# A change to a kernel

A Trainium2 kernel in raw Bass for eight cores. Each change is traced through the code before it is run; then its result is given, and at the end why.

## The inputs

From the reference program:

~~~python
D_MODEL = 1024
BATCH = 1
SEQ = 1024
DEPTH = 1
MIX_WIDTH = D_MODEL
GLA_WIDTH = MIX_WIDTH // 2
GLA_HEADS = 4
GLA_DV = GLA_WIDTH // GLA_HEADS
GLA_DK = GLA_DV // 2
GLA_GATE_RANK = 16
GLA_GATE_NORMALIZER = 16.0
GLA_CHUNK = 64
SB_WIDTH = MIX_WIDTH - GLA_WIDTH
SB_HEAD_DIM = 64
SB_HEADS = SB_WIDTH // SB_HEAD_DIM
SB_BLOCK = 128
MEM_LEN = 256
MEM_HEADS = 4
MEM_HEAD_DIM = D_MODEL // MEM_HEADS
D_FF = -(-8 * D_MODEL // (3 * 256)) * 256
RMS_EPS = 1e-6
GLA_QK_W = GLA_HEADS * GLA_DK
GLA_V_W = GLA_HEADS * GLA_DV
IN_SIZES = (GLA_QK_W, GLA_QK_W, GLA_V_W, GLA_V_W, GLA_GATE_RANK, SB_WIDTH, SB_WIDTH, SB_WIDTH)
D_IN = sum(IN_SIZES)
kernel_name = "hybrid_gla_stickbreaking_memxattn_swiglu"
_drawn_inputs = setup_inputs
def setup_inputs(seed: int = 0) -> dict:
    key = jax.random.key(seed)
    ks = jax.random.split(key, 24)
    f32 = jnp.float32
    def w(k, shape, fan_in):
        return jax.random.normal(k, (DEPTH,) + shape, f32) * (fan_in ** -0.5)
    def gain(k, n):
        return 1.0 + 0.01 * jax.random.normal(k, (DEPTH, n), f32)
    return {
        "x": jax.random.normal(ks[0], (BATCH, SEQ, D_MODEL), f32),
        "mem": jax.random.normal(ks[1], (BATCH, MEM_LEN, D_MODEL), f32),
        "mix_norm_w": gain(ks[2], D_MODEL),
        "w_in": w(ks[3], (D_MODEL, D_IN), D_MODEL),
        "w_gk_up": w(ks[4], (GLA_GATE_RANK, GLA_QK_W), GLA_GATE_RANK),
        "b_gk": 0.1 * jax.random.normal(ks[5], (DEPTH, GLA_QK_W), f32),
        "gla_norm_w": gain(ks[6], GLA_DV),
        "sb_norm_w": gain(ks[7], SB_HEAD_DIM),
        "w_out": w(ks[8], (MIX_WIDTH, D_MODEL), MIX_WIDTH),
        "xattn_norm_w": gain(ks[9], D_MODEL),
        "mem_norm_w": gain(ks[10], D_MODEL),
        "w_mq": w(ks[11], (D_MODEL, D_MODEL), D_MODEL),
        "w_mkv": w(ks[12], (D_MODEL, 2 * D_MODEL), D_MODEL),
        "mq_norm_w": gain(ks[13], MEM_HEAD_DIM),
        "mk_norm_w": gain(ks[14], MEM_HEAD_DIM),
        "w_mo": w(ks[15], (D_MODEL, D_MODEL), D_MODEL),
        "ffn_norm_w": gain(ks[16], D_MODEL),
        "w_gate_up": w(ks[17], (D_MODEL, 2 * D_FF), D_MODEL),
        "w_down": w(ks[18], (D_FF, D_MODEL), D_FF),
    }
def setup_inputs(seed=0):
    import zlib
    import numpy as np
    out = dict(_drawn_inputs(seed))
    spreads = {}
    factors = {'mix_norm_w': 4.708,
     'b_gk': 3.433,
     'gla_norm_w': 8.0,
     'sb_norm_w': 8.0,
     'xattn_norm_w': 8.0,
     'mem_norm_w': 8.0,
     'mq_norm_w': 8.0,
     'mk_norm_w': 8.0,
     'ffn_norm_w': 8.0}
    for name, (base, spread) in spreads.items():
        noise = np.random.default_rng([zlib.crc32(name.encode()), seed]).standard_normal(out[name].shape)
        drawn = base * np.exp(spread * noise) if base else spread * noise
        out[name] = __import__('jax').numpy.asarray(drawn.astype(out[name].dtype))
    for name, factor in factors.items():
        out[name] = (out[name] * factor).astype(out[name].dtype)
    return out
~~~

## The kernel

This version passes the check below. Parts that the changes do not touch are left out, as marked.

~~~python
from contextlib import ExitStack
import concourse.bass as bass
from concourse import mybir
ACT = mybir.ActivationFunctionType
ALU = mybir.AluOpType
AX = mybir.AxisListType
F32 = mybir.dt.float32
F32R = mybir.dt.float32r
BF16 = mybir.dt.bfloat16
CORES = 8
P = 128
SEQ = 1024
D = 1024
KT = D // P
TT = SEQ // P
HALF = 512
# ... lines 17 to 19 left out
GH, GDK, GDV, RANK = 4, 64, 128, 16
# ... lines 21 to 28 left out
PRIOR = SEQ - P
# ... lines 30 to 33 left out
PANELS = [("vs", 4), ("gg", 4), ("qs", 4), ("qg", 2), ("vg", 4), ("ks", 4), ("mk0", 4), ("mk1", 4), ("mv0", 4),
# ... lines 35 to 46 left out
FIRST, PIECES = piece_table()
COUNT = dict(PANELS)
def piece_of(name, j):
    if name in ("gu0", "gu1"):
        return FIRST["gu0"] + j // 2 * 4 + (name == "gu1") * 2 + j % 2
    return FIRST[name] + j
def released(p):
    return (FIRST["vg"] - 1, 1, p) if p < FIRST["vs"] + 4 else (p, 0, p)
def slots(n, extensions, only):
    free = [((-1, 0, -1), s) for s in range(n)]
    for after, more in extensions:
# ... lines 58 to 61 left out
        before, s = min(f for f in free if f[1] not in only or p in only[f[1]])
# ... lines 63 to 66 left out
KEYS_DONE = FIRST["ks"] + 3
EXT = [(KEYS_DONE, 6, 4), (FIRST["wo0"], 6, 2), (FIRST["mq0"], 2, 0), (FIRST["mo0"], 4, 4)]
WO0, WO = range(FIRST["wo0"], FIRST["wo0"] + 4), range(FIRST["wo0"], FIRST["wo1"] + 4)
MO = range(FIRST["mo0"], FIRST["mo1"] + 4)
RAW_AT = [0 + 4 * s for s in range(9)] + [120, 124, 92, 192, 104, 108] + [68 + 4 * s for s in range(4)] + [144, 188] + [148 + 4 * s for s in range(6)]
HI_AT = [36 + 4 * s for s in range(8)] + [128, 200.125, 96, 100] + [84, 88] + [96, 100, 132, 136]
RAW_SLOT = slots(9, [(a, r) for a, r, _ in EXT], {13: WO0, 14: WO0, 19: MO, 20: MO})
HI_SLOT = slots(8, [(a, h) for a, _, h in EXT], {10: WO, 11: WO})
def split_engines():
    hi, lo = [], []
    for name, count in PANELS:
        for j in range(count):
            hi.append("dve" if name == "mv0" and j < 2 or name == "vs" and j >= 2 else "act")
            lo.append("dve")
    return hi, lo
HI_ON, LO_ON = split_engines()
HI_COUNT = [HI_ON[:p + 1].count(HI_ON[p]) for p in range(PIECES)]
# ... lines 84 to 90 stand in the diff
for _g in range(8):
    GROUPS.append((f"ks{_g}", (2, 3, 0, 4, 2, 3, 0, 1)[_g]))
    if _g == 2:
        GROUPS.append(("S", 1))
    if _g == 4:
        GROUPS += [("ga0", 5), ("ga1", 6)]
    if _g == 5:
        GROUPS += [("go0", 7), ("go1", 4)]
GROUPS += [(f"z{u}", (2, 0)[u % 2]) for u in range(UNITS)] + [(f"aT{u}", 3 + u % 2) for u in range(UNITS)]
GROUPS += [("o0", 1), ("o1", 5), ("osum0", 2)]
GROUPS += [(f"mem{g}", 6 + g % 2) for g in range(6)]
GROUPS += [("mixT0", 0), ("osum1", 0), ("wo0", 2), ("wo1", 3), ("x2T0", 0), ("kh0", 6), ("kh1", 7), ("kh2", 4), ("kh3", 5),
           ("x2T1", 1), ("mq0", 2), ("mq1", 3), ("qT0", 6), ("mem6", 4), ("qT1", 7), ("sc0", 0), ("sc1", 1), ("mem7", 5),
           ("pT0", 2), ("pT1", 3), ("ov0", 6), ("ov1", 7), ("mo0", 2), ("mo1", 3), ("x3T0", 0), ("x3T1", 1)]
GROUPS += [(f"gu{c}", 4 + c % 3) for c in range(NCH)] + [(f"hT{c}", c % 2) for c in range(NCH)] + [("dn0", 2), ("dn1", 3)]
def bank_table():
    table, had = {}, [0] * 8
    for name, bank in GROUPS:
# ... lines 109 to 112 left out
def last_uses():
    ends = {"vs": f"vs{TT - 1}", "vg": "S", "ks": "ks7", "mk0": "mem1", "mk1": "mem3", "mv0": "mem5", "mv1": "mem7"}
    group, count, n = {}, {}, 0
    order = sorted((piece_of(name, j), name, j) for name, pieces in PANELS for j in range(pieces))
# ... lines 117 to 125 left out
class Steps:
    def __init__(self, eng, sem):
        self.eng, self.sem, self.done = eng, sem, 0
    def mark(self, ins):
        ins.then_inc(self.sem, 1)
        self.done += 1
        return self.done
    def settle(self, upto=None):
        self.eng.wait_ge(self.sem, upto or self.done)
def build(nc, io):
    with ExitStack() as ctx:
        BASE = 16512
        def at(name, kb, shape, dt=F32):
            return nc.alloc_sbuf_tensor_at(name, shape, dt, offset=BASE + int(kb * 1024))
        def sem(name):
            return ctx.enter_context(nc.semaphore(name))
# ... lines 142 to 145 left out
        xhi = at("xhi", X, [P, KT, SEQ], F32R)
        xraw = at("xraw", X + 32, [P, KT, SEQ])
        xlo = at("xlo", X + 32, [P, KT, SEQ], F32R)
# ... lines 149 to 152 left out
        ks = at("ks", XN, [P, 4, SEQ])
        G = 148
        kgt = at("kgt", G, [P, TT, 256])
        pre = at("pre", G + 8, [P, 2, SEQ])
        gt = at("gt", G + 16, [P, 2, SEQ])
# ... lines 158 to 160 left out
        lrt = at("lrt", G + 20, [3 * RANK, SEQ], F32R)
# ... lines 162 to 165 left out
        yhi = at("yhi", G + 16, [P, KT, 256], F32R)
        negm = at("negm", G + 8, [P, P])
        kx = at("kx", G + 16, [P, 2, NSUB, P])
        gsq = at("gsq", G + 16, [P, GH, GDV])
        qx = at("qx", G + 20, [P, 3, 2, P])
        at_sb = at("at_sb", G + 8, [P, 2, 2, P])
        mraw = at("mraw", G + 8, [P, KT, MEM])
        mlo = at("mlo", G + 8, [P, KT, MEM], F32R)
        mhi = at("mhi", G + 16, [P, KT, MEM], F32R)
        kraw = at("kraw", G, [P, 2, D])
        V = 172
        vs = at("vs", V, [P, TT, 512])
# ... lines 178 to 184 stand in the diff
        prob = at("prob", V + 12, [P, 4, MEM])
        qsT = at("qsT", 188, [P, 4, P])
        osq = at("osq", 196, [P, 4 * P])
        ors = at("ors", 198, [P, 4 * P])
        gout = at("gout", 190, [P, 512])
        vgo = at("vgo", 192, [P, 512])
        qgT = at("qgT", 194, [P, 2, P])
        qtok = at("qtok", 195, [P, 768])
        kgT = at("kgT", 197, [P, 2, P])
        wgu = at("wgu", 195, [3 * RANK, 256])
        wgu_split = at("wgu_split", 196, [3 * RANK, 256], F32R)
        state = at("state", 198, [P, 2, P])
        csum = at("csum", 199, [P, 2, P + 1])
        rb = at("rb", 200.125, [P, SEQ])
# ... lines 199 to 202 left out
        att = [at(f"att{i}", X + 2 * i, [P, HALF]) for i in range(4)]
        brk = [at(f"brk{i}", X + 8 + 2 * i, [P, HALF]) for i in range(2)]
        stick = [at(f"stick{i}", X + 12 + 4 * i, [P, SEQ]) for i in range(2)]
# ... lines 206 to 213 left out
        C = 204.125
        ident = at("ident", C, [P, P])
        ones = at("ones", C + 0.5, [P, P])
        gmask = at("gmask", C + 1, [P, P])
        ident_b = at("ident_b", C + 1.5, [P, P], BF16)
        negm_b = at("negm_b", C + 1.75, [P, P], BF16)
        wcols = at("wcols", C + 2, [P, WC_N])
        small = at("small", C + 2.1875, [P, 192])
        ssq, lnv, rstd, rstd8 = small[:, 0:10], small[:, 10:20], small[:, 20:30], small[:, 30:31]
        gss, gln, grs = small[:, 32:36], small[:, 36:40], small[:, 40:44]
        kss, kln, krs = small[:, 44:52], small[:, 52:60], small[:, 60:68]
        x2s, x2ln, r2, r2sq = small[:, 92:95], small[:, 95:96], small[:, 96:97], small[:, 97:98]
        qss, qln, rq, mx, nb, den, rden = (small[:, 100 + 4 * i:104 + 4 * i] for i in range(7))
# ... lines 227 to 232 stand in the diff
        bank_full = [sem(f"bank_full{b}") for b in range(8)]
        bank_free = [sem(f"bank_free{b}") for b in range(8)]
        raw_landed = [sem(f"raw_landed{s}") for s in range(len(RAW_AT))]
        hi_made = {e: sem(f"hi_made_{e}") for e in ("act", "dve")}
        lo_made = {e: sem(f"lo_made_{e}") for e in ("dve",)}
        w_used = sem("w_used")
        wcols_landed, wgu_landed, mem_landed = sem("wcols_landed"), sem("wgu_landed"), sem("mem_landed")
        xres_landed, out_landed = sem("xres_landed"), sem("out_landed")
        kgw_landed = [sem(f"kgw_landed{k}") for k in range(KT)]
        x_landed = [sem(f"x_landed{k}") for k in range(KT + 1)]
        xn_landed = [sem(f"xn_landed{s}") for s in range(4)]
# ... lines 244 to 250 stand in the diff
        gx_ready, ge_ready, gm_ready, gr_ready = (sem(n) for n in ("gx_ready", "ge_ready", "gm_ready", "gr_ready"))
        mem_hi, mem_lo, kcomb_ready, kr_ready, kn_ready = (sem(n) for n in ("mem_hi", "mem_lo", "kcomb_ready", "kr_ready", "kn_ready"))
        sb_brk, sb_att, sb_av = sem("sb_brk"), sem("sb_att"), sem("sb_av")
        blocks_ready, o_sq, o_r, o_hi, o_lo = (sem(n) for n in ("blocks_ready", "o_sq", "o_r", "o_hi", "o_lo"))
        hT_hi, hT_lo = sem("hT_hi"), sem("hT_lo")
        x2_sq, x2_ss, r2_ready = sem("x2_sq"), sem("x2_ss"), sem("r2_ready")
        q_sq, rq_arg, rq_ln, rq_ready, nb_ready, p_ready = (sem(n) for n in ("q_sq", "rq_arg", "rq_ln", "rq_ready", "nb_ready", "p_ready"))
        x3_sq, x3_ss, r3_ready = sem("x3_sq"), sem("x3_ss"), sem("r3_ready")
        f_gate, f_hi, out_ready = sem("f_gate"), sem("f_hi"), sem("out_ready")
        act_step, dve_step, pool_step = sem("act_step"), sem("dve_step"), sem("pool_step")
        def wait_full(eng, name):
            b, n = BANK[name]
            eng.wait_ge(bank_full[b], n + 1)
        def wait_evacuated(eng, name):
            b, n = BANK[name]
            eng.wait_ge(bank_free[b], n + 1)
        def wait_bank(eng, name):
            b, n = BANK[name]
            if n:
                eng.wait_ge(bank_free[b], n)
        def full(name):
            return bank_full[BANK[name][0]]
        def freed(name):
            return bank_free[BANK[name][0]]
# ... lines 275 to 297 left out
        def column_parts(k):
            return [slice(0, HALF), slice(HALF, SEQ)] if k == 0 else [slice(0, SEQ)]
        block = ctx.enter_context(nc.Block())
        @block.sync
        def _(sp):
            def piece(p):
                s, before = RAW_SLOT[p]
                if before >= 0:
                    wait_used(sp, before)
                sp.dma_start(raw[s][:], io["weights"][p]).then_inc(raw_landed[s], 16)
            def pieces(a, b):
                for p in range(a, b):
                    piece(p)
            def tile(n, src):
                if n >= 4:
                    sp.wait_ge(xn_squared, n - 3)
                sp.dma_start(xn[n % 4][:], src).then_inc(xn_landed[n % 4], 16)
            def earlier_tile(t):
                if t < 2:
                    sp.wait_ge(xn_squared, TT + 1 + t)
                else:
                    sp.wait_ge(xn_used, t - 1)
                sp.dma_start(xn[t % 2][:], io["x_n"][t + 1]).then_inc(xn_landed[t % 2], 16)
            for k in range(KT):
                for n, c in enumerate(column_parts(k)):
                    sp.dma_start(xraw[:, k, c], io["x_t"][k][:, c]).then_inc(x_landed[k + KT * n], 16)
                    if n == 0:
                        if k == 0:
                            sp.dma_start(wcols[:], io["wcols"]).then_inc(wcols_landed, 16)
                        sp.dma_start(kgraw[:, k, :], io["w_kg"][:, k, :]).then_inc(kgw_landed[k], 16)
            sp.dma_start(wgu[:], io["w_gk_up3"]).then_inc(wgu_landed, 16)
# ... lines 329 to 335 stand in the diff
            for t in range(2):
                earlier_tile(t)
            pieces(FIRST["ks"], FIRST["ks"] + 4)
            for t in range(2, TT - 1):
                earlier_tile(t)
            pieces(FIRST["mk0"], FIRST["mk1"])
            wait_full(sp, "go1")
            sp.dma_start(mraw[:], io["mem_t"]).then_inc(mem_landed, 16)
            early = [p for p in range(FIRST["mq0"], FIRST["mq1"]) if RAW_SLOT[p][1] <= FIRST["mv0"] + 1]
            pieces(FIRST["mk1"], FIRST["mq0"] + len(early))
            wait_full(sp, "o1")
            sp.dma_start(xres[:], io["x_n"][0]).then_inc(xres_landed, 16)
            pieces(FIRST["mq0"] + len(early), PIECES)
            for i, (_, a, b) in enumerate(OUT_PARTS):
                sp.wait_ge(out_ready, i + 1)
                sp.dma_start(io["out"][:, a:b], xres[:, a:b]).then_inc(out_landed, 16)
            sp.wait_ge(out_landed, 16 * len(OUT_PARTS))
        @block.gpsimd
        def _(pool):
            st = Steps(pool, pool_step)
            pool.memset(ones[:], 1.0).then_inc(ones_ready, 1)
            for t, v in ((ident, 0.0), (gmask, 1.0), (negm, MASKED)):
                st.mark(pool.memset(t[:], v))
            st.settle()
            def select(t, op, fill):
                return pool.affine_select(out=t[:], in_=t[:], compare_op=op, fill=fill, base=0, pattern=[[-1, P]],
                                          channel_multiplier=1)
            st.mark(select(ident, ALU.not_equal, 1.0))
            st.mark(select(gmask, ALU.is_ge, 0.0))
            st.mark(select(negm, ALU.is_ge, 0.0))
# ... lines 366 to 372 stand in the diff
        def _(pe):
            def three(dst, s_hi, s_lo, m_hi, m_lo, first, last):
                pe.matmul(dst, s_hi, m_hi, start=first, stop=False, skip_group_check=True)
                pe.matmul(dst, s_lo, m_hi, start=False, stop=False, skip_group_check=True)
                return pe.matmul(dst, s_hi, m_lo, start=False, stop=last, skip_group_check=True)
            def split_ready(p):
                pe.wait_ge(hi_made[HI_ON[p]], HI_COUNT[p])
                pe.wait_ge(lo_made[LO_ON[p]], LO_COUNT[p])
            def panel_k(name, k, per):
                p, w = piece_of(name, k // per), 1024 // per
                c = slice((k % per) * w, (k % per + 1) * w)
                return p, w_hi_of(p)[:, c], w_lo_of(p)[:, c]
            def token_group(name, group, dst, s_hi, s_lo, per=2, wait_k=None, last_use=True, ks_=range(KT)):
                for k in ks_:
# ... lines 387 to 392 left out
                        wait_k(k)
                    ins = three(dst, s_hi(k), s_lo(k), m_hi, m_lo, k == 0, k == KT - 1)
                    if k == KT - 1:
                        ins.then_inc(full(group), 1)
                    elif last_use and k % per == per - 1:
                        ins.then_inc(w_used, 1)
            def transposes(group, srcs, wait=True):
                if wait:
                    wait_bank(pe, group)
                for j, src in enumerate(srcs):
                    n = src.shape[0]
                    ins = pe.transpose(bank(group)[0:src.shape[1], j * P:j * P + n], src, ident[0:n, 0:n])
# ... lines 405 to 411 stand in the diff
                if last:
                    ins.then_inc(full(f"kg{t}"), 1)
            def key_products(k, tiles, part):
                pe.wait_ge(x_hi, part + 1)
                pe.wait_ge(kgw_hi, k + 1)
                for t in tiles:
                    key_product(k, t, xhi, kghi, first=k == 0)
                pe.wait_ge(kgw_lo, k + 1)
                for t in tiles:
                    key_product(k, t, xhi, kglo)
                pe.wait_ge(x_lo, part + 1)
                for t in tiles:
# ... lines 424 to 436 left out
                key_product(k, t, xlo, kghi, last=True)
            def own(name, group, per=2, width=512, ks_=range(KT), last_use=True):
                token_group(name, group, bank(group)[:, 0:width], lambda k: xhi[:, k, 0:P], lambda k: xlo[:, k, 0:P], per, ks_=ks_,
                            last_use=last_use)
            def value_products(t):
                tk = slice(t * P, (t + 1) * P)
                token_group("vs", f"vs{t}", bank(f"vs{t}"), lambda k: xhi[:, k, tk], lambda k: xlo[:, k, tk], last_use=t == TT - 1)
            def ranks_turned():
                pe.wait_ge(consts_ready, 1)
                pe.wait_ge(lr3_ready, 1)
                for hf in range(2):
                    wait_bank(pe, f"lrT{hf}")
# ... lines 449 to 461 stand in the diff
                for f in range(2):
                    for hf in range(2):
                        g = f"gate{f}{hf}"
                        wait_evacuated(pe, f"lrT{hf}")
                        wait_bank(pe, g)
                        pe.matmul(bank(g), wgu_split[:, f * P:(f + 1) * P], lrt[:, hf * HALF:(hf + 1) * HALF], start=True,
                                  stop=True).then_inc(full(g), 1)
            def decays_turned():
                pe.wait_ge(decay_ready, 1)
                for b in range(4):
                    transposes(f"kT{b}", [gt[:, pr, t * P:(t + 1) * P] for t in range(2 * b, min(2 * b + 2, TT - 1)) for pr in range(2)])
            value_products(0)
# ... lines 474 to 480 stand in the diff
            value_products(4)
            value_products(5)
            decays_turned()
            own("qs", "qs")
            value_products(6)
            own("qg", "qg", 4, 256)
            value_products(7)
            wait_evacuated(pe, "qs")
            transposes("qsT", [qtok[:, j * P:(j + 1) * P] for j in range(4)])
            wait_evacuated(pe, "qg")
            pe.wait_ge(own_keys, 1)
            transposes("qgT", [qtok[:, 512 + j * P:512 + (j + 1) * P] for j in range(2)] + [kgt[:, 0, j * P:(j + 1) * P] for j in range(2)])
            own("vg", "vg", last_use=False)
            def key_group(g, ks_=range(KT)):
                f, hf = g // 2, g % 2
                for k in ks_:
# ... lines 497 to 501 left out
                    c, fc = slice(hf * HALF, (hf + 1) * HALF), slice(f * P, (f + 1) * P)
# ... lines 503 to 505 left out
                    if k == KT - 1:
                        ins.then_inc(full(f"ks{g}"), 1)
            for t in range(TT - 1):
# ... lines 509 to 515 left out
                for k in range(KT):
# ... lines 517 to 521 left out
                    if t == TT - 2 and k % 2:
                        ins.then_inc(full(y), 1)
# ... lines 524 to 527 left out
            for k in range(KT):
# ... lines 529 to 535 left out
                if k == KT - 1:
                    ins.then_inc(full("S"), 1)
                elif k % 2:
                    ins.then_inc(w_used, 1)
            def gla_scores(a, b):
                for n in range(a, b):
# ... lines 542 to 547 left out
                    for r in range(2):
# ... lines 549 to 551 left out
                        if n == 2 * NSUB - 1:
                            ins.then_inc(full(f"ga{r}"), 1)
            def gla_outputs():
# ... lines 555 to 566 left out
                for pr in range(2):
                    for r in range(2):
                        rows = slice(64 * r, 64 * r + 64)
                        ins = pe.matmul(dst(r, pr), qx[rows, 1, pr, :], state[rows, pr, :], start=False, stop=True, skip_group_check=True)
                        if pr == 1:
                            ins.then_inc(full(f"go{r}"), 1)
# ... lines 573 to 579 left out
            def scores(d):
                pr, hf = d // 2, d % 2
                units, c = (2 * d, 2 * d + 1), slice(hf * HALF, (hf + 1) * HALF)
# ... lines 583 to 587 left out
                for r, u in enumerate(units):
                    rows = slice(SBD * r, SBD * r + SBD)
                    ins = pe.matmul(bank(f"z{u}"), qsT[rows, pr, :], ks[rows, pr, c], start=True, stop=hf == 1, skip_group_check=True)
                    if hf == 1:
                        ins.then_inc(full(f"z{u}"), 1)
                if hf == 0:
                    for u in units:
                        pe.matmul(bank(f"z{u}")[:, 0:P], ident_b[:], negm_b[:], start=False, stop=True,
                                  skip_group_check=True).then_inc(full(f"z{u}"), 1)
# ... lines 597 to 600 left out
            def values(d):
                pr, hf = d // 2, d % 2
# ... lines 603 to 610 left out
                for j in range(4):
                    for r in range(2):
                        h = 2 * pr + r
                        ins = pe.matmul(bank(o)[SBD * r:SBD * r + SBD, pr % 2 * P:(pr % 2 + 1) * P],
                                        vs[:, 4 * hf + j, h * SBD:(h + 1) * SBD], attT[r][:, j, :], start=d % 4 == 0 and j == 0,
                                        stop=hf == 1 and j == 3, skip_group_check=True)
                ins.then_inc(full(o) if d % 4 == 3 else sb_av, 1)
            def output_sums(n):
# ... lines 619 to 621 left out
                pe.matmul(bank(f"osum{n}")[:, 0:2 * P], ones[:], osq[:, 2 * P * n:2 * P * (n + 1)], start=True,
                          stop=True).then_inc(full(f"osum{n}"), 1)
# ... lines 624 to 690 left out
            for n in range(2):
# ... lines 692 to 699 left out
                ins.then_inc(full(f"sc{n}"), 1)
# ... lines 701 to 704 left out
            for n in range(2):
# ... lines 706 to 713 left out
                ins.then_inc(full(f"ov{n}"), 1)
# ... lines 715 to 719 left out
            def down(c):
# ... lines 721 to 723 left out
                for f, n in [(f, n) for n in range(2) for f in range(2)] if last else [(f, n) for f in range(2) for n in range(2)]:
# ... lines 725 to 728 left out
                    cc = slice(n * HALF, (n + 1) * HALF)
                    ins = three(bank(f"dn{n}"), hidhi[c % 2][:, f, :], hidlo[c % 2][:, f, :], w_hi_of(p)[:, cc], w_lo_of(p)[:, cc],
                                c == 0 and f == 0, last and f == 1)
                    if last and f == 1:
                        ins.then_inc(full(f"dn{n}"), 1)
# ... lines 734 to 748 left out
        def _(act):
# ... lines 750 to 777 left out
            for t in range(1, TT, 2):
                wait_full(act, f"kg{t}")
                act.activation(lr[:, t, :], bank(f"kg{t}")[:, 256:KG], ACT.Copy)
                act.activation(kgt[:, t, :], bank(f"kg{t}")[:, 0:256], ACT.Copy).then_inc(freed(f"kg{t}"), 1)
            squares(0, TT)
            act.wait_ge(xn_squared, TT)
            inverse_root(rstd[:, 0:TT], lnv[:, 0:TT], ssq[:, 0:TT], 1.0 / D, rstd_ready)
            def value_tile(t):
                wait_full(act, f"vs{t}")
                act.activation(vs[:, t, :], bank(f"vs{t}"), ACT.Identity, scale=rstd[:, t:t + 1]).then_inc(freed(f"vs{t}"), 1)
            act.wait_ge(rstd_ready, 1)
            value_tile(0)
            value_tile(1)
            high("gg", 0, 2)
# ... lines 792 to 800 stand in the diff
                    wait_full(act, g)
                    act.activation(pre[:, f, hf * HALF:(hf + 1) * HALF], bank(g), ACT.Identity,
                                   bias=wcols[:, WC_BGK + f:WC_BGK + f + 1]).then_inc(freed(g), 1)
            for f in range(2):
                for hf in range(2):
                    wait_evacuated(act, f"gate{f}{hf}")
            st.mark(act.activation(gt[:], pre[:], ACT.Abs))
            st.settle()
            st.mark(act.activation(gt[:], gt[:], ACT.Exp, scale=-1.0))
            high("gg", 2)
            st.settle()
            act.activation(gt[:], gt[:], ACT.Ln, bias=1.0).then_inc(log_ready, 1)
            value_tile(2)
            value_tile(3)
            high("qs", 0, 2)
            act.wait_ge(sums_ready, 1)
            act.activation(gt[:, :, 0:PRIOR], gt[:, :, 0:PRIOR], ACT.Exp, scale=1.0 / 16).then_inc(decay_ready, 1)
            value_tile(4)
            high("qs", 2)
            value_tile(5)
            for t in range(TT - 1):
                act.wait_ge(kt_made, t + 1)
                act.activation(ktokhi[:, t, :], kgt[:, t + 1, :], ACT.Identity).then_inc(kt_hi, 1)
            wait_full(act, "gg")
            act.activation(gout[:], bank("gg"), ACT.Silu, scale=rstd[:, 0:1]).then_inc(freed("gg"), 1)
# ... lines 826 to 832 stand in the diff
            act.activation(qtok[:, 512:768], bank("qg")[:, 0:256], ACT.Identity, scale=rstd8).then_inc(freed("qg"), 1)
            squares(TT, TT + 2)
            act.wait_ge(xn_squared, TT + 2)
            inverse_root(rstd[:, TT:TT + 2], lnv[:, TT:TT + 2], ssq[:, TT:TT + 2], 1.0 / D, rstd_ready)
            def earlier_high(t):
                act.wait_ge(xn_landed[t % 2], 16 * (4 + t // 2))
                act.activation(xthi[t % 2][:], xn[t % 2][:], ACT.Identity).then_inc(xt_hi, 1)
            high("vg")
            value_tile(7)
            wait_full(act, "qsT")
            act.activation(qsT[:].rearrange("p j t -> p (j t)"), bank("qsT"), ACT.Copy).then_inc(freed("qsT"), 1)
            earlier_high(0)
            earlier_high(1)
            high("ks")
            wait_full(act, "vg")
            act.activation(vgo[:], bank("vg"), ACT.Identity, scale=rstd[:, 0:1]).then_inc(freed("vg"), 1)
# ... lines 849 to 866 left out
            def memory_out(g):
                wait_full(act, f"mem{g}")
                dst = (kraw if g < 4 else vmem)[:, g % 2, (g // 2 % 2) * HALF:(g // 2 % 2 + 1) * HALF]
                if g == 0:
                    wait_full(act, "go1")
                act.activation(dst, bank(f"mem{g}"), ACT.Identity, scale=rstd[:, TT + g % 2:TT + g % 2 + 1]).then_inc(freed(f"mem{g}"), 1)
            def break_terms(u):
# ... lines 874 to 879 left out
                act.activation(att[u % 4][:], bank(f"z{u}"), ACT.Sigmoid).then_inc(freed(f"z{u}"), 1)
# ... lines 881 to 885 left out
            def weights_turned(u):
# ... lines 887 to 889 left out
                act.activation(attT[u % 2][:].rearrange("p j q -> p (j q)"), bank(f"aT{u}"), ACT.Copy).then_inc(freed(f"aT{u}"), 1)
# ... lines 891 to 915 left out
            def outputs_root(n):
                c, g = slice(2 * P * n, 2 * P * (n + 1)), f"osum{n}"
                wait_full(act, g)
                act.activation(ors[:, c], bank(g)[:, 0:2 * P], ACT.Ln, bias=EPS, scale=1.0 / SBD).then_inc(freed(g), 1)
# ... lines 920 to 965 left out
            def sum_of_squares(n, sums, squared):
                act.activation(osq[:], xres[:, n * HALF:(n + 1) * HALF], ACT.Square,
# ... lines 968 to 980 left out
            for q in range(4):
# ... lines 982 to 985 left out
                ins.then_inc(freed(f"kh{q}"), 1)
# ... lines 987 to 992 left out
            for n in range(2):
                wait_full(act, f"qT{n}")
                act.activation(qT[:, 4 * n:4 * n + 4, :].rearrange("p k t -> p (k t)"), bank(f"qT{n}"), ACT.Copy).then_inc(freed(f"qT{n}"), 1)
            high("mo0")
            for n in range(2):
                act.wait_ge(nb_ready, n + 1)
                for h in range(2 * n, 2 * n + 2):
                    ins = act.activation(prob[:, h, :], bank(f"sc{n}")[:, (h % 2) * MEM:(h % 2 + 1) * MEM], ACT.Exp, bias=nb[:, h:h + 1],
                                         scale=rq[:, h:h + 1], accum_out=den[:, h:h + 1])
                    if h % 2:
                        ins.then_inc(freed(f"sc{n}"), 1)
            for n in range(2):
# ... lines 1005 to 1008 left out
                act.activation(probt[:, 4 * n:4 * n + 4, :].rearrange("p k t -> p (k t)"), bank(f"pT{n}"), ACT.Copy).then_inc(freed(f"pT{n}"), 1)
# ... lines 1010 to 1037 left out
            def hidden_high(c):
                wait_full(act, f"hT{c}")
                if c >= 2:
                    wait_used(act, FIRST[f"dn{c - 2}"] + 1)
# ... lines 1042 to 1053 left out
        def _(dve):
# ... lines 1055 to 1067 left out
            for k in range(KT):
                dve.wait_ge(kgw_hi, k + 1)
                dve.tensor_tensor(kglo[:, k, :], kgraw[:, k, :], kghi[:, k, :].bitcast(F32), ALU.subtract).then_inc(kgw_lo, 1)
                for n, c in enumerate(column_parts(k)):
                    dve.wait_ge(x_hi, k + n + (k > 0) + 1)
                    dve.scalar_tensor_tensor(out=xlo[:, k, c], in0=xraw[:, k, c], scalar=wcols[:, WC_MIX + k:WC_MIX + k + 1],
                                             in1=xhi[:, k, c].bitcast(F32), op0=ALU.mult, op1=ALU.subtract).then_inc(x_lo, 1)
# ... lines 1075 to 1077 left out
            def keys_out(t):
                wait_full(dve, f"kg{t}")
                dve.tensor_copy(lr[:, t, :], bank(f"kg{t}")[:, 256:KG])
                dve.tensor_copy(kgt[:, t, :], bank(f"kg{t}")[:, 0:256]).then_inc(freed(f"kg{t}"), 1)
            low("vs", 0, 2)
            keys_out(0)
            low("vs", 2)
            for t in range(2, TT, 2):
                keys_out(t)
            dve.wait_ge(rstd_ready, 1)
            for t in range(TT):
                wait_evacuated(dve, f"kg{t}")
            scaled = st.mark(dve.tensor_tensor(lrs[:], lr[:], rstd[:, 0:TT].unsqueeze(2).to_broadcast([P, TT, RANK]), ALU.mult))
            st.settle(scaled)
            st.mark(dve.tensor_copy(lr3[:, :, 2 * RANK:3 * RANK], lrs[:]))
            high_part = st.mark(dve.tensor_copy(lr3[:, :, 0:RANK], lrs[:]))
# ... lines 1094 to 1102 stand in the diff
            dve.wait_ge(log_ready, 1)
            st.mark(dve.scalar_tensor_tensor(out=pre[:], in0=pre[:], scalar=0.0, in1=gt[:], op0=ALU.min, op1=ALU.subtract))
            st.mark(dve.memset(csum[:, :, 0:1], 0.0))
            st.settle()
            st.mark(dve.memset(gt[:, :, 0:1], 0.0))
            for f in range(2):
                ins = dve.tensor_tensor_scan(out=gt[:, f, 1:PRIOR], data0=pre[:, f, P:SEQ - 1], data1=pre[:, f, P:SEQ - 1],
                                             initial=0.0, op0=ALU.add, op1=ALU.bypass)
            ins.then_inc(sums_ready, 1)
            for f in range(2):
                st.mark(dve.tensor_tensor_scan(out=csum[:, f, 1:P + 1], data0=pre[:, f, 0:P], data1=pre[:, f, 0:P], initial=0.0,
                                               op0=ALU.add, op1=ALU.bypass))
            low("qs")
            def decayed(t):
                g, tile = f"kT{t // 2}", kgt[:, t + 1, :]
                wait_full(dve, g)
                dve.scalar_tensor_tensor(out=tile, in0=tile, scalar=rstd_sq[:, t + 1:t + 2], in1=bank(g)[:, (t % 2) * 256:(t % 2 + 1) * 256],
                                         op0=ALU.mult, op1=ALU.mult).then_inc(kt_made, 1)
            def decayed_low(t):
# ... lines 1122 to 1124 left out
                if t % 2 or t == TT - 2:
                    ins.then_inc(freed(f"kT{t // 2}"), 1)
# ... lines 1127 to 1130 left out
                    decayed_low(t - 1)
            decayed_low(TT - 2)
            low("qg")
            low("vg")
            wait_full(dve, "qgT")
            dve.tensor_copy(qgT[:].rearrange("p j t -> p (j t)"), bank("qgT")[:, 0:256])
            dve.tensor_copy(kgT[:].rearrange("p j t -> p (j t)"), bank("qgT")[:, 256:512]).then_inc(freed("qgT"), 1)
            def earlier_low(t):
                dve.wait_ge(xt_hi, t + 1)
                dve.tensor_tensor(xtlo[t % 2][:], xn[t % 2][:], xthi[t % 2][:].bitcast(F32), ALU.subtract).then_inc(xt_lo, 1)
            earlier_low(0)
            earlier_low(1)
# ... lines 1143 to 1150 stand in the diff
                dve.tensor_tensor(ks[:, f, c], bank(f"ks{g}"), rb[:, c], ALU.mult).then_inc(freed(f"ks{g}"), 1)
            def scale_columns(dst, src, col, n, width):
                return dve.tensor_tensor(dst, src.rearrange("p (k c) -> p k c", k=n),
                                         wcols[:, col:col + n].unsqueeze(2).to_broadcast([P, n, width]), ALU.mult)
            for b in range(4):
                wait_full(dve, f"y{b}")
                if b == 0:
                    for q in range(4):
                        wait_full(dve, f"y{q}")
                scale_columns(yraw[:, 2 * b:2 * b + 2, :], bank(f"y{b}"), WC_MIX + 2 * b, 2, 256).then_inc(freed(f"y{b}"), 1)
            for b in range(4):
                dve.wait_ge(y_hi, b + 1)
# ... lines 1163 to 1170 left out
                    ins = dve.tensor_copy(state[rows, pr, :], bank("S")[rows, pr * 256 + r * P:pr * 256 + (r + 1) * P])
            ins.then_inc(freed("S"), 1)
            cex = csum[:, :, 0:P]
            ref = csum[:, :, SUB // 2:P:SUB]
            st.mark(dve.tensor_tensor(kx[:], cex.unsqueeze(2).to_broadcast([P, 2, NSUB, P]),
                                      ref.unsqueeze(3).to_broadcast([P, 2, NSUB, P]), ALU.subtract))
            st.mark(dve.tensor_tensor(qx[:, 0].rearrange("p a (s j) -> p a s j", j=SUB), ref.unsqueeze(3).to_broadcast([P, 2, NSUB, SUB]),
                                      cex.rearrange("p a (s j) -> p a s j", j=SUB), ALU.subtract))
            st.mark(dve.tensor_tensor(qx[:, 1], csum[:, :, P:P + 1].to_broadcast([P, 2, P]), cex, ALU.subtract))
# ... lines 1180 to 1184 left out
            dve.tensor_tensor(kx[:], kx[:], kgT[:].unsqueeze(2).to_broadcast([P, 2, NSUB, P]), ALU.mult)
            dve.tensor_tensor(qx[:, 0:2], qx[:, 0:2], qgT[:].unsqueeze(1).to_broadcast([P, 2, 2, P]), ALU.mult).then_inc(gm_ready, 1)
# ... lines 1187 to 1189 left out
            for r in range(2):
                wait_full(dve, f"ga{r}")
                dve.tensor_tensor(at_sb[:, r], bank(f"ga{r}")[:, 0:2 * P].rearrange("p (a i) -> p a i", a=2),
                                  gmask[:].unsqueeze(1).to_broadcast([P, 2, P]), ALU.mult).then_inc(freed(f"ga{r}"), 1)
# ... lines 1194 to 1196 left out
            for h in (0, 2, 1, 3):
                g = gout[:, h * GDV:(h + 1) * GDV]
                ins = dve.scalar_tensor_tensor(out=g, in0=bank(f"go{h % 2}")[:, h // 2 * GDV:(h // 2 + 1) * GDV], scalar=grs[:, h:h + 1],
                                               in1=g, op0=ALU.mult, op1=ALU.mult)
                if h == 2:
                    ins.then_inc(freed("go0"), 1)
            ins.then_inc(freed("go1"), 1)
            for k in range(KT):
                dve.wait_ge(mem_hi, k + 1)
                dve.scalar_tensor_tensor(out=mlo[:, k, :], in0=mraw[:, k, :], scalar=wcols[:, WC_MEM + k:WC_MEM + k + 1],
                                         in1=mhi[:, k, :].bitcast(F32), op0=ALU.mult, op1=ALU.subtract).then_inc(mem_lo, 1)
            st.mark(dve.tensor_tensor(kcomb, wcols[:, WC_MQ:WC_MQ + 2], wcols[:, WC_MK:WC_MK + 2], ALU.mult))
            st.settle()
            dve.tensor_scalar(kcomb, kcomb, 1.0 / 16, None, ALU.mult).then_inc(kcomb_ready, 1)
# ... lines 1211 to 1213 left out
            def break_weight(u):
                left = stick[u % 2][:, u // 2 % 2 * HALF:(u // 2 % 2 + 1) * HALF]
                st.settle(scanned[u])
                wait_evacuated(dve, f"z{u}")
                dve.tensor_tensor(att[u % 4][:], att[u % 4][:], left, ALU.mult).then_inc(sb_att, 1)
# ... lines 1219 to 1221 left out
            def running_product(u):
                dve.wait_ge(sb_brk, u + 1)
                a, run = u // 2 % 2 * HALF, stick[u % 2]
                n = HALF - 1 if a else HALF
                before = run[:, a:a + 1] if a else 1.0
                scanned[u] = st.mark(dve.tensor_tensor_scan(out=run[:, a + 1:a + n + 1], data0=brk[u % 2][:, 0:n],
                                                            data1=brk[u % 2][:, 0:n], initial=before, op0=ALU.mult, op1=ALU.bypass))
# ... lines 1229 to 1240 left out
            def turned_scaled(which, n):
# ... lines 1242 to 1244 left out
                scale_columns(dst, src, (WC_XA if which == "x2" else WC_FFN) + 4 * n, 4, P).then_inc(freed(g), 1)
            def turned_low(which, n):
# ... lines 1247 to 1250 left out
                if buf == "a":
# ... lines 1252 to 1254 left out
                    if which == "mix":
                        ins = dve.scalar_tensor_tensor(out=dst, in0=src, scalar=wcols[:, WC_GLA:WC_GLA + 1], in1=high_part, op0=ALU.mult,
# ... lines 1257 to 1259 left out
                    ins.then_inc(freed(g), 1)
                else:
                    dve.tensor_tensor(dst, hT32[buf][:, c, :], high_part, ALU.subtract).then_inc(hT_lo, 1)
            def outputs_scaled(n):
                c = slice(2 * P * n, 2 * P * (n + 1))
                dve.wait_ge(o_r, n + 1)
                dve.tensor_tensor(ors[:, c], bank(f"o{n}")[:, 0:2 * P], ors[:, c], ALU.mult).then_inc(freed(f"o{n}"), 1)
            def outputs_low(n):
                k = slice(4 + 2 * n, 6 + 2 * n)
                dve.wait_ge(o_hi, n + 1)
                dve.scalar_tensor_tensor(out=hT["a"][1][:, k, :].rearrange("p k t -> p (k t)"), in0=ors[:, 2 * P * n:2 * P * (n + 1)],
                                         scalar=wcols[:, WC_SB:WC_SB + 1],
                                         in1=hT["a"][0][:, k, :].rearrange("p k t -> p (k t)").bitcast(F32), op0=ALU.mult,
# ... lines 1273 to 1280 left out
            def residual(group, n):
                wait_full(dve, group)
                c = slice(n * HALF, (n + 1) * HALF)
                dve.tensor_tensor(xres[:, c], xres[:, c], bank(group), ALU.add).then_inc(freed(group), 1)
            def query_half(n):
                wait_full(dve, f"mq{n}")
                dve.tensor_copy(q_sb[:, n * HALF:(n + 1) * HALF], bank(f"mq{n}")).then_inc(freed(f"mq{n}"), 1)
# ... lines 1288 to 1302 left out
            st.mark(dve.tensor_tensor(r2sq, r2, r2, ALU.mult))
# ... lines 1304 to 1309 left out
            dve.tensor_scalar(qss, qss, r2sq, None, ALU.mult).then_inc(rq_arg, 1)
            dve.wait_ge(rq_ln, 1)
            dve.tensor_scalar(rq, qln, r2, None, ALU.mult).then_inc(rq_ready, 1)
            low("mo0", 0, 3)
            dve.wait_ge(rq_ready, 1)
            for n in range(2):
# ... lines 1316 to 1319 left out
                dve.scalar_tensor_tensor(out=nb[:, h], in0=mx[:, h], scalar=-1.0, in1=rq[:, h], op0=ALU.mult, op1=ALU.mult).then_inc(nb_ready, 1)
# ... lines 1321 to 1324 left out
            for n in range(2):
                h = slice(2 * n, 2 * n + 2)
                dve.tensor_tensor(prob[:, h, :], prob[:, h, :], rden[:, h].unsqueeze(2).to_broadcast([P, 2, MEM]), ALU.mult).then_inc(p_ready, 1)
# ... lines 1328 to 1346 left out
            def hidden(c):
# ... lines 1348 to 1351 left out
                dve.scalar_tensor_tensor(out=hid[c % 2][:], in0=bank(f"gu{c}")[:, CHUNK:2 * CHUNK], scalar=r3, in1=sgate[c % 2][:],
                                         op0=ALU.mult, op1=ALU.mult).then_inc(freed(f"gu{c}"), 1)
            def hidden_low(c):
                dve.wait_ge(f_hi, c + 1)
                dve.tensor_tensor(hidlo[c % 2][:].rearrange("p f t -> p (f t)"), bank(f"hT{c}")[:, 0:CHUNK],
                                  hidhi[c % 2][:].rearrange("p f t -> p (f t)").bitcast(F32), ALU.subtract).then_inc(freed(f"hT{c}"), 1)
# ... lines 1358 to 1367 left out
            for n, a, b in OUT_PARTS:
                wait_full(dve, f"dn{n}")
                dve.tensor_tensor(xres[:, a:b], xres[:, a:b], bank(f"dn{n}")[:, a - n * HALF:b - n * HALF],
                                  ALU.add).then_inc(out_ready, 1)
def lay_out(inputs):
# ... lines 1373 to 1381 left out
    made = {"gg": panel(w_in, COL_GG, 512), "qs": panel(w_in, COL_QS, 512), "qg": panel(w_in, COL_QG, 256),
            "vs": panel(w_in, COL_VS, 512), "vg": panel(w_in, COL_VG, 512), "ks": panel(w_in, COL_KS, 512)}
    for n in range(2):
        made[f"mk{n}"] = panel(w_mkv, n * HALF, HALF)
        made[f"mv{n}"] = panel(w_mkv, D + n * HALF, HALF)
        made[f"wo{n}"] = panel(rows(inputs["w_out"]), n * HALF, HALF)
        made[f"mq{n}"] = panel(rows(inputs["w_mq"]), n * HALF, HALF)
        made[f"mo{n}"] = panel(rows(inputs["w_mo"]), n * HALF, HALF)
    for c in range(NCH):
        both = np.concatenate([w_gu[:, c * CHUNK:(c + 1) * CHUNK], w_gu[:, DFF + c * CHUNK:DFF + (c + 1) * CHUNK]], axis=1)
# ... lines 1392 to 1411 left out
    for core in range(CORES):
        skip = (CORES - 1 - core) * P
        window = np.concatenate([back[skip:], np.zeros((skip, D), back.dtype)])
        maps.append({**shared, "x_n": np.ascontiguousarray(window.reshape(TT, P, D)),
                     "x_t": np.ascontiguousarray(window.T.reshape(KT, P, SEQ))})
    return maps
def kernel(**inputs):
# ... lines 1419 to 1423 left out
    io = {name: nc.dram_tensor(name, a.shape, F32, kind="ExternalInput").ap() for name, a in maps[0].items()}
    io["out"] = nc.dram_tensor("out", (P, D), F32, kind="ExternalOutput").ap()
# ... lines 1426 to 1428 left out
    return out.reshape(1, SEQ, D)
~~~

## The check

Each version is built for the chip and then run in the instruction-level simulator with its race detector on. The run must end, and the outputs must be finite and agree with the reference within bounds. A version can fail by a data race, a semaphore race, a deadlock, NaN or inf, wrong values, a read of memory that it has not written, or a refusal by the build. The simulator fills memory that was never written with NaN and refuses most reads of bytes that still belong to an earlier tile.

## Change 1, to the kernel above

~~~diff
--- before.py
+++ after.py
@@ -84,7 +84,7 @@
 LO_COUNT = [LO_ON[:p + 1].count(LO_ON[p]) for p in range(PIECES)]
 OUT_PARTS = [(0, 0, HALF), (1, HALF, HALF + CHUNK), (1, HALF + CHUNK, 2 * HALF)]
 GROUPS = [(f"kg{_t}", (7, 6, 0, 1, 2, 3, 4, 5)[_t]) for _t in range(TT)]
-GROUPS += [("vs0", 7), ("vs1", 6), ("vs2", 0), ("lrT0", 4), ("lrT1", 5), ("rb0", 2), ("rb1", 3),
+GROUPS += [("vs0", 7), ("vs1", 6), ("vs2", 0), ("lrT0", 4), ("lrT1", 5),
            ("gate00", 1), ("gate01", 4), ("gate10", 5), ("gate11", 7), ("vs3", 6), ("gg", 2), ("vs4", 0), ("vs5", 7),
            ("kT0", 0), ("kT1", 1), ("kT2", 3), ("kT3", 4), ("qs", 5), ("vs6", 6), ("qg", 2), ("vs7", 7),
            ("qsT", 5), ("qgT", 2), ("vg", 0), ("y0", 4), ("y1", 5), ("y2", 7), ("y3", 6)]
@@ -178,7 +178,6 @@
         kgraw = at("kgraw", V, [P, KT, KG])
         kglo = at("kglo", V, [P, KT, KG], F32R)
         kghi = at("kghi", V + 8.5, [P, KT, KG], F32R)
-        diag = at("diag", V + 17.5, [P, TT, P])
         xres = at("xres", V, [P, D])
         q_sb = at("q_sb", V + 4, [P, D])
         qT = at("qT", V + 8, [P, KT, P])
@@ -227,6 +226,7 @@
         x3s, x3ln, r3 = small[:, 128:131], small[:, 131:132], small[:, 132:133]
         kcomb = small[:, 134:136]
         rstd_sq = small[:, 136:144]
+        rstd_row = nc.dram_tensor("rstd_row", (TT, P), F32, kind="Internal").ap()
         ps_all = ctx.enter_context(nc.psum_tensor("ps_all", [P, 8, HALF], F32))
         def bank(name):
             return ps_all[:, BANK[name][0], :]
@@ -244,7 +244,8 @@
         xn_squared, xn_used = sem("xn_squared"), sem("xn_used")
         ones_ready = sem("ones_ready")
         consts_ready, kgw_hi, kgw_lo, x_hi, x_lo = (sem(n) for n in ("consts_ready", "kgw_hi", "kgw_lo", "x_hi", "x_lo"))
-        rstd_ready, diag_ready, log_ready, sums_ready = (sem(n) for n in ("rstd_ready", "diag_ready", "log_ready", "sums_ready"))
+        row_written, rb_landed = sem("row_written"), sem("rb_landed")
+        rstd_ready, rstd8_ready, log_ready, sums_ready = (sem(n) for n in ("rstd_ready", "rstd8_ready", "log_ready", "sums_ready"))
         lr3_ready, wgu_hi, wgu_lo, decay_ready, own_keys = (sem(n) for n in ("lr3_ready", "wgu_hi", "wgu_lo", "decay_ready", "own_keys"))
         kt_made = sem("kt_made")
         kt_hi, xt_hi, xt_lo, y_hi, y_lo = (sem(n) for n in ("kt_hi", "xt_hi", "xt_lo", "y_hi", "y_lo"))
@@ -329,7 +330,13 @@
             pieces(FIRST["vs"], FIRST["vs"] + 4)
             for t in range(TT):
                 tile(t, io["x_n"][t])
-            pieces(FIRST["gg"], 13)
+            pieces(FIRST["gg"], FIRST["gg"] + 2)
+            sp.wait_ge(rstd_ready, 1)
+            with nc.allow_non_contiguous_dma(reason="one value of a token each"):
+                sp.dma_start(rstd_row.rearrange("t p -> p t"), rstd[:, 0:TT]).then_inc(row_written, 16)
+            pieces(FIRST["gg"] + 2, 13)
+            sp.wait_ge(row_written, 16)
+            sp.dma_start(rb[:], rstd_row.rearrange("t p -> (t p)").unsqueeze(0).to_broadcast([P, SEQ])).then_inc(rb_landed, 16)
             for t in range(2):
                 tile(TT + t, io["mem_n"][t])
             pieces(13, FIRST["ks"])
@@ -366,7 +373,8 @@
             st.settle()
             st.mark(pool.tensor_copy(ident_b[:], ident[:]))
             pool.tensor_copy(negm_b[:], negm[:]).then_inc(consts_ready, 1)
-            wait_full(pool, "rb1")
+            wait_full(pool, "kg0")
+            pool.wait_ge(consts_ready, 1)
             pool.memset(ones[0:SBD, SBD:P], 0.0)
             pool.memset(ones[SBD:P, 0:SBD], 0.0).then_inc(blocks_ready, 1)
         @block.tensor
@@ -405,7 +413,7 @@
                 ins.then_inc(full(group), 1)
             pe.wait_ge(ones_ready, 1)
             for _ in range(WARM_UP):
-                pe.matmul(bank("rb0")[:, 0:P], ones[:], ones[:], start=True, stop=True)
+                pe.matmul(bank("kg0")[:, 0:P], ones[:], ones[:], start=True, stop=True)
             def key_product(k, t, tokens, keys, first=False, last=False):
                 ins = pe.matmul(bank(f"kg{t}")[:, 0:KG], tokens[:, k, t * P:(t + 1) * P], keys[:, k, :], start=first, stop=last,
                                 skip_group_check=True)
@@ -449,13 +457,6 @@
                     for t in range(4):
                         ins = pe.transpose(bank(f"lrT{hf}")[0:3 * RANK, t * P:(t + 1) * P], lr3[:, 4 * hf + t, :].bitcast(F32), ident[:])
                     ins.then_inc(full(f"lrT{hf}"), 1)
-            def rstd_rows():
-                pe.wait_ge(diag_ready, 1)
-                for hf in range(2):
-                    wait_bank(pe, f"rb{hf}")
-                    for t in range(4):
-                        ins = pe.matmul(bank(f"rb{hf}")[:, t * P:(t + 1) * P], ones[:], diag[:, 4 * hf + t, :], start=True, stop=True)
-                    ins.then_inc(full(f"rb{hf}"), 1)
             def gates():
                 pe.wait_ge(wgu_hi, 1)
                 pe.wait_ge(wgu_lo, 1)
@@ -474,7 +475,6 @@
             value_products(1)
             value_products(2)
             ranks_turned()
-            rstd_rows()
             gates()
             value_products(3)
             own("gg", "gg")
@@ -792,9 +792,6 @@
             for hf in range(2):
                 wait_full(act, f"lrT{hf}")
                 act.activation(lrt[:, hf * HALF:(hf + 1) * HALF], bank(f"lrT{hf}")[0:3 * RANK, :], ACT.Copy).then_inc(freed(f"lrT{hf}"), 1)
-            for hf in range(2):
-                wait_full(act, f"rb{hf}")
-                act.activation(rb[:, hf * HALF:(hf + 1) * HALF], bank(f"rb{hf}"), ACT.Copy).then_inc(freed(f"rb{hf}"), 1)
             for f in range(2):
                 for hf in range(2):
                     g = f"gate{f}{hf}"
@@ -826,7 +823,7 @@
             act.preload_act_table_set("natural_log_exp_and_others")
             high("qg")
             wait_full(act, "qs")
-            act.wait_ge(diag_ready, 1)
+            act.wait_ge(rstd8_ready, 1)
             act.activation(qtok[:, 0:512], bank("qs"), ACT.Identity, scale=rstd8).then_inc(freed("qs"), 1)
             value_tile(6)
             wait_full(act, "qg")
@@ -1094,9 +1091,7 @@
             st.settle(high_part)
             dve.tensor_tensor(lr3[:, :, RANK:2 * RANK], lrs[:], lr3[:, :, 0:RANK].bitcast(F32), ALU.subtract).then_inc(lr3_ready, 1)
             dve.wait_ge(consts_ready, 1)
-            for t in range(TT):
-                dve.tensor_scalar(diag[:, t, :], ident[:], rstd[:, t:t + 1], None, ALU.mult)
-            dve.tensor_scalar(rstd8, rstd[:, 0:1], GDK ** -0.5, None, ALU.mult).then_inc(diag_ready, 1)
+            dve.tensor_scalar(rstd8, rstd[:, 0:1], GDK ** -0.5, None, ALU.mult).then_inc(rstd8_ready, 1)
             st.mark(dve.tensor_tensor(rstd_sq, rstd[:, 0:TT], rstd[:, 0:TT], ALU.mult))
             dve.tensor_scalar(kgt[:, 0, :], kgt[:, 0, :], rstd[:, 0:1], None, ALU.mult).then_inc(own_keys, 1)
             low("gg")
@@ -1143,8 +1138,7 @@
             low("ks")
             for t in range(2, TT - 1):
                 earlier_low(t)
-            for hf in range(2):
-                wait_evacuated(dve, f"rb{hf}")
+            dve.wait_ge(rb_landed, 16)
             def key_tile(g):
                 f, c = g // 2, slice((g % 2) * HALF, (g % 2 + 1) * HALF)
                 wait_full(dve, f"ks{g}")
~~~

### Trace

1. The diff, hunk by hunk.
 - `GROUPS`: `rb0` (bank 2) and `rb1` (bank 3) go, so indices in banks 2 and 3 shift down.
 - `diag` (189.5 to 193.5 KiB) goes.
 - `rstd_row`, an Internal DRAM tensor (8, 128), is new.
 - Semaphores: `row_written`, `rb_landed` and `rstd8_ready` are added, `diag_ready` goes.
 - SP: a store `rstd` to `rstd_row` after gg's first two pieces, and a broadcast load into `rb` after piece 12.
 - Pool: `wait_full(pool, "kg0")` plus `consts_ready` replace the wait for `rb1` before `ones` changes.
 - PE: warm-up moves to the bank of `kg0` (7), and `rstd_rows` goes.
 - ACT: the two `rb` evacuations go, and the `qs` evacuation waits `rstd8_ready`.
 - DVE: the diag products go, `rstd8` increments `rstd8_ready`, and the key scaling waits `rb_landed`.

2. Bank 2 was kg4, rb0, gg, qg, qgT and is now kg4, gg, qg, qgT. `wait_bank` for gg becomes `bank_free[2] >= 1`. That increment comes from DVE's `keys_out(4)`, attached to the last read of kg4. gg is then evacuated by ACT (value 2), then qg by ACT (3), then qgT by DVE (4). PE starts each group only after the previous free, so increments from two engines cannot swap. Bank 3 was kg5, rb1, kT2. kT2 now waits `bank_free[3] >= 1`, which ACT gives for t=5 in `range(1, TT, 2)`. All indices come from the table, so waits and increments shift together.

3. Does the warm-up in bank 7 damage kg0? It writes columns 0:128 with start and stop set. The first kg0 product has `start=first` at k=0 and writes columns 0:KG. The Trainium skill states in its TensorE page that matmuls start and complete in program order, and that matmul clears and overwrites. No reader touches bank 7 before `full("kg0")`. No stale sum enters.

4. `ones` is now altered early. Readers before the change of content: the warm-up matmuls and, formerly, the rb products. The latter are gone. `full("kg0")` is attached to a kg0 matmul issued after every warm-up, so their reads are done. PE had waited `ones_ready`, so the first memset of `ones` is finished too. The next printed reader is `output_sums`, which wants the block form; its waiting lines are left out and unchanged. Both memsets cover disjoint quarters, and `blocks_ready` sits on the second. Do both need finishing before a reader proceeds? They are as they stood before the diff, and they write partitions 0:64 and 64:128. The Trainium skill says Q7 cores do not hold each other back between Pool instructions, so the first could in principle trail on its own cores. The pair and its increment are not altered.

5. `consts_ready` on Pool: one increment, on the `negm_b` copy, and this wait asks for 1. DVE and PE also wait 1. No other increment can meet it.

6. The rstd store. `sp.wait_ge(rstd_ready, 1)`: `inverse_root` on ACT increments once for columns 0:8 and again for 8:10 much later, in order on ACT. Value 1 means columns 0:8. DVE waits the same value. Source is [128, 8] of `small`; the destination `"t p -> p t"` is [128 step 1, 8 step 128], equal shapes and equal dtype, so HWDGE without a cast is legal. The last dim is not contiguous, and the store is wrapped in `allow_non_contiguous_dma`. Single-element descriptors: 1024 over 16 engines, 64 each, against 65,535. Columns 0:8 of `rstd` are never rewritten in the printed lines; the mem call writes 8:10.

7. The load. `sp.wait_ge(row_written, 16)` is the full count of the only DMA on that semaphore, so the DRAM bytes have landed before the read is issued. The skill's DMA page asks for exactly that wait. The source is [128 step 0, 1024 step 1], a repeated source, which is allowed. `rb` is [128, 1024]. Value: rb[:, 128t+q] = rstd_row[t, q] = rstd[q, t]. The old product `ones`ᵀ·diag gave the same rstd[q, t]. First t=0 gives columns 0:128, middle t=4 gives 512:640, last t=7 gives 896:1024. The scaling is the same.

8. Can SP block? FIRST is vs 0, gg 4, qs 8, qg 12, vg 14, ks 18. Nine raw slots hold pieces 0 to 8. vs pieces are ranked after piece 13, so piece 9 waits use of 4, 10 of 5, 11 of 6, 12 of 7. At `rstd_ready`, pieces 0 to 5 and all eight x tiles are already issued. ACT reaches `inverse_root` after the odd kg tiles and the squares, which need x, the key weights and xn tiles, all earlier on SP. Tiles 4 to 7 need `xn_squared` 1 to 4, from squares of tiles already sent. ACT's printed `high("gg", 0, 2)` comes after the root and needs only pieces 4 and 5. Then 6 to 8 go freely and 9 to 12 wait for gg products, which follow `gates()`. Does anything before the gg products need `rb`? Only `key_tile` reads it, after `low("ks")`. There is no cycle. The rb load precedes the mem tiles and the ks pieces, whose consumers come later still.

9. Bytes of `rb`: 200.125 to 204.125 KiB. csum ends at 199 KiB + 1032 B, below 200.125 KiB. `C` starts at 204.125. HI slot 9 is also 200.125, but it is an extension opened after `KEYS_DONE` = 21. Could its first write overtake the DMA? The load was issued before pieces 18 to 21 were even fetched, yet issue is not landing. Reuse must already follow the DVE reads in `key_tile`, and those now follow `rb_landed >= 16`. The lines between `high` and that reuse are left out and unchanged. `rb` is not loaded twice.

10. Waits lost with the removed block. PE's `diag_ready` implied DVE past `lr3` and `consts_ready`; `ranks_turned` still waits `consts_ready` and `lr3_ready`. ACT's write of `pre` at 156 KiB overlaps `negm`: its read ended before `consts_ready`, which PE waited before the gate groups. `lrt` is still evacuated before each gate matmul through `wait_evacuated`. ACT's `gout` at 190 and `vgo` at 192 overlapped diag, and with diag gone that hazard vanishes.

11. `rstd8`: DVE writes it after its `rstd_ready` wait, and ACT waits `rstd8_ready` before the `qs` evacuation; the `qg` use follows on ACT. `rstd_sq` is marked, and `st.settle()` after the csum memset covers it before `decayed`. The semaphore total rises by two; the printed lists hold fewer than the 256 on the core, of which some are reserved.

12. Weighing: bank counts, the DRAM round trip, the queue order and the values all close. The riskiest new access is the DMA write of `rb` against the DVE read, closed by `dve.wait_ge(rb_landed, 16)` behind `sp.wait_ge(row_written, 16)`. Residual doubt rests on omitted lines that might read the full `ones` or occupy rb's bytes early. The forecast is a pass.

Verdict before the run: it passes the check (chance of passing: 87 in 100).

### Result

The version passed the check.

## Why change 1 passed

A near version failed with a data race:

~~~text
RaceCondition: Serialization hazard (Pool instruction with Q7 core 4 writing SBUF partitions 64-79 then Pool instruction with Q7 core 0 writing SBUF partitions 64-79): the earlier instruction is Pool instruction #14 and engine Pool is only synchronized with Pool instructions through #12 when the current instruction issues; two Q7 cores both reading, or both writing, the same 16 SBUF partitions at the same time can corrupt data and hang the Pool engine (seen on trn2 hardware). Make the Pool engine wait for the earlier instruction's completion before it issues the current one.
Earlier instruction:
[cut]
~~~

From that version to this one:

~~~diff
--- before.py
+++ after.py
@@ -375,4 +375,5 @@
             pool.tensor_copy(negm_b[:], negm[:]).then_inc(consts_ready, 1)
             wait_full(pool, "kg0")
+            pool.wait_ge(consts_ready, 1)
             pool.memset(ones[0:SBD, SBD:P], 0.0)
             pool.memset(ones[SBD:P, 0:SBD], 0.0).then_inc(blocks_ready, 1)
~~~

The most exposed place is the Pool queue. The settled `select(negm, ...)` is followed by a copy to `ident_b` and a copy to `negm_b`, neither waited for by `st.settle()`, and then by the two memsets of `ones`. Both copies start at partition 0, so Q7 core 4 writes partitions 64-79. `pool.memset(ones[SBD:P, 0:SBD], 0.0)` starts at partition 64, so core 0 writes those same partitions. Pool issue order does not keep different cores apart.

Before the change, `wait_full(pool, "rb1")` gave the protection indirectly. PE built rb1 after `pe.wait_ge(diag_ready, 1)`, and DVE raised `diag_ready` after `dve.wait_ge(consts_ready, 1)`, which the `negm_b` copy increments. `wait_full(pool, "kg0")` carries no such chain in the printed lines: the key products wait for x and key-weight semaphores.

The near version had only that kg0 wait. Its message puts instruction #14, core 4, against a later one, core 0, on partitions 64-79, with Pool synchronized only through #12. Only the two copies stand between the settled `select(negm, ...)` and the memsets, so with #12 as the last synchronized instruction they are #13 and #14, and #14 is the `negm_b` copy. The first memset uses cores 0 to 3 on partitions 0-63, so the later instruction, core 0 on partitions 64-79, is the second memset. The only differing line, `pool.wait_ge(consts_ready, 1)`, makes Pool wait for that copy's completion. The rule comes from the message; a skill page supports that consecutive Pool instructions are no barrier between cores. Chip behaviour of this version: not run.

The trace in hindsight. The forecast was right, but the decisive hazard was never closed. Step 5 checked `consts_ready` only as a count ("no other increment can meet it") and did not say what the wait orders. Step 10, listing lost waits, omitted the order that rb1 gave Pool.

Step 4 is false in "the first could in principle trail on its own cores": counted from their start partitions, both 64-partition memsets run on cores 0 to 3, each taking them in order.

Step 12 is false in calling the `rb` load "the riskiest new access": the near version failed on Pool's own writes.

Steps 4 and 9 leaned on left-out lines; the pass settles them for the checker only.

To carry over. When a Pool wait is moved to an earlier event, list what the old wait implied about Pool's own earlier instructions. Then map the Q7 cores from each operand's start partition, since a memset starting at partition 64 uses other cores on those partitions than a full-height copy does.
